# A change to a kernel

A Trainium2 kernel in Tile for eight cores. Each change is traced through the code before it is run; then its result is given, and at the end why.

## The inputs

From the reference program:

~~~python
D_MODEL = 2048
BATCH = 1
SEQ = 256
DEPTH = 2
N_HEADS = 16
HEAD_DIM = 128
N_KV_HEADS = 4
Q_GROUP = N_HEADS // N_KV_HEADS
ATT_WIDTH = N_HEADS * HEAD_DIM
KV_WIDTH = N_KV_HEADS * HEAD_DIM
MOBA_BLOCK = 256
MOBA_TOPK = 3
Q_CHUNK = 128
SWA_WINDOW = 128
SWA_BLOCK = 128
NUM_BUCKETS = 32
MAX_DISTANCE = 128
D_FF = 5504
CONV_WIDTH = 3
N_A_LAYERS = DEPTH // 2
N_B_LAYERS = DEPTH - N_A_LAYERS
ALPHA = (2.0 * DEPTH) ** 0.25
BETA = (8.0 * DEPTH) ** -0.25
LN_EPS = 1e-5
NEG = -1e30
kernel_name = "yoco_moba_swa_convffn_deepnorm"
_drawn_inputs = setup_float32
def setup_float32(seed: int = 0) -> dict:
    key = jax.random.key(0)
    ks = jax.random.split(key, 16)
    f32 = jnp.float32
    nrm = lambda k, shape, s: jax.random.normal(k, shape, f32) * s
    x = nrm(ks[0], (BATCH, SEQ, D_MODEL), 1.0)
    rel_bias = nrm(ks[1], (NUM_BUCKETS, N_HEADS), 0.5)
    qkv_scale = jnp.concatenate([jnp.ones((2 * ATT_WIDTH,), f32), jnp.full((ATT_WIDTH,), BETA, f32)])
    moba_w_qkv = nrm(ks[2], (N_A_LAYERS, D_MODEL, 3 * ATT_WIDTH), D_MODEL ** -0.5) * qkv_scale
    moba_w_o = nrm(ks[3], (N_A_LAYERS, ATT_WIDTH, D_MODEL), BETA * ATT_WIDTH ** -0.5)
    kv_scale = jnp.concatenate([jnp.ones((KV_WIDTH,), f32), jnp.full((KV_WIDTH,), BETA, f32)])
    swa_w_kv = nrm(ks[4], (D_MODEL, 2 * KV_WIDTH), D_MODEL ** -0.5) * kv_scale
    swa_w_q = nrm(ks[5], (N_B_LAYERS, D_MODEL, ATT_WIDTH), D_MODEL ** -0.5)
    swa_sinks = nrm(ks[6], (N_B_LAYERS, N_HEADS), 1.0)
    swa_w_o = nrm(ks[7], (N_B_LAYERS, ATT_WIDTH, D_MODEL), BETA * ATT_WIDTH ** -0.5)
    ffn_w_up = nrm(ks[8], (DEPTH, D_MODEL, 2 * D_FF), D_MODEL ** -0.5)
    ffn_conv_w = nrm(ks[9], (DEPTH, CONV_WIDTH, 2 * D_FF), CONV_WIDTH ** -0.5)
    ffn_conv_b = nrm(ks[10], (DEPTH, 2 * D_FF), 0.01)
    ffn_w_down = nrm(ks[11], (DEPTH, D_FF, D_MODEL), BETA * D_FF ** -0.5)
    ln_g = 1.0 + nrm(ks[12], (DEPTH, 2, D_MODEL), 0.02)
    ln_b = nrm(ks[13], (DEPTH, 2, D_MODEL), 0.02)
    return {"x": x, "rel_bias": rel_bias, "moba_w_qkv": moba_w_qkv, "moba_w_o": moba_w_o,
            "swa_w_kv": swa_w_kv, "swa_w_q": swa_w_q, "swa_sinks": swa_sinks, "swa_w_o": swa_w_o,
            "ffn_w_up": ffn_w_up, "ffn_conv_w": ffn_conv_w, "ffn_conv_b": ffn_conv_b,
            "ffn_w_down": ffn_w_down, "ln_g": ln_g, "ln_b": ln_b}
def setup_float32(seed=0):
    import zlib
    import numpy as np
    out = dict(_drawn_inputs(seed))
    spreads = {}
    factors = {'swa_sinks': 25.728, 'ffn_conv_b': 8.0, 'rel_bias': 2.822, 'swa_w_q': 2.747}
    for name, (base, spread) in spreads.items():
        noise = np.random.default_rng([zlib.crc32(name.encode()), seed]).standard_normal(out[name].shape)
        drawn = base * np.exp(spread * noise) if base else spread * noise
        out[name] = __import__('jax').numpy.asarray(drawn.astype(out[name].dtype))
    for name, factor in factors.items():
        out[name] = (out[name] * factor).astype(out[name].dtype)
    return out
def setup_inputs():
    return {k: jnp.asarray(v).astype(jnp.bfloat16) for k, v in setup_float32(0).items()}
~~~

## The kernel

This version passes the check below.

~~~python
import math
import ml_dtypes
import numpy as np
import concourse.bass as bass
from concourse import mybir
BF = mybir.dt.bfloat16
F32 = mybir.dt.float32
ACT = mybir.ActivationFunctionType
ALU = mybir.AluOpType
AX = mybir.AxisListType
GROUPS = [list(range(8))]
ALL8 = ("core_a", "core_b", "hbm")
D = 2048
KT = 16
HD = 128
DFF = 5504
CH = 688
ALPHA = 4.0 ** 0.25
EPS = 1e-5
NEG = -1e30
SCALE = HD ** -0.5
NV = 384
ORDER = "SAASAASAAAASAABBABABAAAABBBBBABSSSBABBBBABBAAAABAABAABAAAABBBBBBBBABABBAABBBABAABBAAABABAAABBABABAAAABBBBABBABBABAABAABAABAAABBBBBABAABBABBBAAABBABBABBBA"
def input_shard_spec():
    return {
        "rel_bias": (None, ALL8),
        "moba_w_o": (None, ALL8, None),
        "swa_w_q": (None, None, ALL8),
        "swa_sinks": (None, ALL8),
        "swa_w_o": (None, ALL8, None),
        "ffn_w_down": (None, ALL8, None),
    }
def _bucket(n):
    n = max(n, 0)
    if n < 16:
        return n
    big = 16 + int(np.float32(np.log(np.float32(n) / np.float32(16))) / np.float32(math.log(8.0)) * np.float32(16))
    return min(big, 31)
def _onehot():
    oh = np.zeros((33, 2, NV), np.float32)
    for i in range(NV):
        d = 255 - i
        oh[_bucket(d), :, i] = 1.0
        if d < 0:
            oh[32, :, i] = NEG
        if d >= 128:
            oh[32, 1, i] = NEG
    return oh.astype(ml_dtypes.bfloat16)
def kernel(tc, ins, outs):
    nc = tc.nc
    out = outs[0]
    V, S, T, G = nc.vector, nc.scalar, nc.tensor, nc.gpsimd
    cst_np = np.zeros((128, 3, 128), np.float32)
    cst_np[:, 0] = np.eye(128)
    for p in range(128):
        cst_np[p, 1, p % 16::16] = 1.0 / D
        cst_np[p // 16, 2, p] = 1.0
    cst_d = nc.inline_tensor(cst_np.astype(ml_dtypes.bfloat16), name="cst_d")
    oh_d = nc.inline_tensor(_onehot(), name="oh_d")
    skew_d = nc.dram_tensor("skew_d", [128, 4 * NV], BF, kind="Internal")
    with (
        tc.sbuf_pool(name="wt", bufs=1) as wt,
        tc.sbuf_pool(name="cst", bufs=1) as cst,
        tc.sbuf_pool(name="act", bufs=2) as sb,
        tc.psum_pool(name="ps", bufs=1) as ps,
    ):
        def up_ps(shape, name, dt=F32):
            return ps.tile(shape, dt, tag="up", bufs=2, name=name)
        def dn_ps(shape, name, dt=F32):
            return ps.tile(shape, dt, tag="dn", bufs=3, name=name)
        def at_ps(shape, name, dt=F32):
            return ps.tile(shape, dt, tag="att", bufs=3, name=name)
        pid = nc.sync.partition_id()
        chain = []
        def wload(o, i):
            ins_ = nc.sync.dma_start(out=o, in_=i)
            dep = 4 if len(chain) < 16 else 3
            if len(chain) >= dep:
                tc.add_manual_dep(
                    ins_.ins, chain[-dep].ins.name,
                    mybir.DependencyInfo(mybir.DependencyClass.Sync, mybir.DependencyReason.DATA),
                    reason="load pacing",
                )
            chain.append(ins_)
        scr0 = wt.tile([128, KT, CH], BF, tag="ug1", name="scr0")[:].rearrange("p k f -> p (k f)")
        scr1 = wt.tile([128, KT, CH], BF, tag="uv1", name="scr1")[:].rearrange("p k f -> p (k f)")
        cst3 = cst.tile([128, 3, 128], BF, name="cst3")
        nc.scalar.dma_start(out=cst3[:], in_=cst_d[:])
        ident = cst3[:, 0, :]
        sel = cst3[0:8, 2, :]
        oh = scr1[0:33, 3072:3072 + 2 * NV].rearrange("p (a n) -> p a n", a=2)
        nc.scalar.dma_start(out=oh, in_=oh_d[:])
        rb = cst.tile([33, 2], BF, name="rb")
        nc.scalar.dma_start(out=rb[0:32, :], in_=ins["rel_bias"][:, :])
        bindt = cst.tile([128, 128], F32, name="bindt")
        sink = cst.tile([128, 2], BF, name="sink")
        nc.scalar.dma_start(out=sink[:], in_=ins["swa_sinks"].broadcast_to([128, 2]))
        x = ins["x"]
        xtok = []
        xa = scr0[:, 0:D]
        wload(xa[:, 0:1024], x[0, 0:128, 0:1024])
        wload(xa[:, 1024:2048], x[0, 0:128, 1024:2048])
        xtok.append(xa)
        wqkv = ins["moba_w_qkv"][0].rearrange("(k p) f -> p k f", p=128)
        wq0 = wt.tile([128, KT, 256], BF, tag="wa", name="wq0")
        wk0 = wt.tile([128, KT, 256], BF, tag="wb", name="wk0")
        wv0 = wt.tile([128, KT, 256], BF, tag="wc", name="wv0")
        for nm, w_, base in (("q0", wq0, 0), ("k0", wk0, 2048), ("v0", wv0, 4096)):
            for k0 in (0, 4, 8, 12):
                wload(w_[:, k0:k0 + 4, :], wqkv[:, k0:k0 + 4, bass.ds(pid * 256 + base, 256)])
        xb = scr0[:, D:2 * D]
        def load_wo(src, tag, name):
            w = wt.tile([128, 2, D], BF, tag=tag, name=name)
            for h in range(2):
                for c0 in (0, 1024):
                    wload(w[:, h, c0:c0 + 1024], src[0, h * 128:(h + 1) * 128, c0:c0 + 1024])
            return w
        hres = [cst.tile([128, 256], BF, name=f"xres{hf}") for hf in range(2)]
        gb = cst.tile([128, 8, 256], BF, name="gb")
        crow = scr1[0:8, 0:2 * CH].rearrange("p (a n) -> p a n", a=2)
        gbrow = scr1[0:8, 4096:6144].rearrange("p (j i f) -> p j i f", j=2, i=4)
        def s_conv_w():
            nc.sync.dma_start(
                out=crow[0:6, :, :],
                in_=ins["ffn_conv_w"].rearrange("l j (g f) -> (l j) g f", g=2)[:, :, bass.ds(pid * CH, CH)],
            )
        def s_conv_b():
            nc.sync.dma_start(
                out=crow[6:8, :, :],
                in_=ins["ffn_conv_b"].rearrange("l (g f) -> l g f", g=2)[:, :, bass.ds(pid * CH, CH)],
            )
        def s_ln(j):
            nm = ("ln_g", "ln_b")[j]
            nc.sync.dma_start(out=gbrow[:, j], in_=ins[nm].rearrange("l i (c f) -> c (l i) f", c=8))
        def s_res(hf):
            nc.sync.dma_start(
                out=hres[hf][:],
                in_=x[0, bass.ds(pid * 16 + hf * 128, 16), :].rearrange("t (c f) -> c t f", c=8),
            )
        for c0 in (0, 1024):
            wload(xb[:, c0:c0 + 1024], x[0, 128:256, c0:c0 + 1024])
        xtok.append(xb)
        s_conv_w()
        wo0 = load_wo(ins["moba_w_o"], "wo0", "wo0")
        s_conv_b()
        small = [lambda: s_res(0), lambda: s_ln(0), lambda: s_ln(1), lambda: s_res(1)]
        def load_up(l):
            g = wt.tile([128, KT, CH], BF, tag=f"ug{l}", name=f"upg{l}")
            v = wt.tile([128, KT, CH], BF, tag=f"uv{l}", name=f"upv{l}")
            src = ins["ffn_w_up"][l].rearrange("(k p) f -> p k f", p=128)
            for c0, cn, ks in ((0, 256, 4), (256, 432, 2)):
                for w_, base in ((g, 0), (v, DFF)):
                    for k0 in range(0, KT, ks):
                        wload(w_[:, k0:k0 + ks, c0:c0 + cn], src[:, k0:k0 + ks, bass.ds(pid * CH + base + c0, cn)])
                        if small:
                            small.pop(0)()
            return g, v, wt.tile([128, KT, 128], BF, tag="wr", name=f"rem{l}")
        def load_down(l):
            a = wt.tile([128, 4, D], BF, tag="ug0" if l else "dn0a", name=f"dna{l}")
            b = wt.tile([128, 2, D], BF, tag="uv0" if l else "wc", name=f"dnb{l}")
            src = ins["ffn_w_down"][l]
            for k in range(4):
                for c0 in (0, 1024):
                    wload(a[:, k, c0:c0 + 1024], src[k * 128:(k + 1) * 128, c0:c0 + 1024])
            for c0 in (0, 1024):
                wload(b[0:112, 0, c0:c0 + 1024], src[512:624, c0:c0 + 1024])
            nc.gpsimd.memset(b[0:64, 1, :], 0.0)
            wload(b[64:128, 1, :], src[624:688, :])
            return a, b
        wup = [None, None]
        wdn = [None, None]
        wup[0] = load_up(0)
        wdn[0] = load_down(0)
        wq1 = wt.tile([128, KT, 256], BF, tag="wa", name="wq1")
        sq = ins["swa_w_q"][0].rearrange("(k p) f -> p k f", p=128)
        for k0 in (0, 4, 8, 12):
            wload(wq1[:, k0:k0 + 4, :], sq[:, k0:k0 + 4, :])
        wkv1 = wt.tile([128, 2, KT, HD], BF, tag="wb", name="wkv1")
        skv = ins["swa_w_kv"].rearrange("(k p) f -> p k f", p=128)
        kvh = pid // 2
        for j in range(2):
            for k0 in (0, 4, 8, 12):
                wload(wkv1[:, j, k0:k0 + 4, :], skv[:, k0:k0 + 4, bass.ds(kvh * HD + j * 512, HD)])
        wo1 = load_wo(ins["swa_w_o"], "wo0", "wo1")
        wup[1] = load_up(1)
        wdn[1] = load_down(1)
        mhalf = cst.tile([128, 1], F32, name="mhalf")
        warm = cst.tile([128, 1], BF, name="warm")
        rbx = cst.tile([33, 2, 128], BF, name="rbx")
        vrep = scr1[:, 1536:1536 + 4 * NV].rearrange("p (a n) -> p a n", a=4)
        biast = cst.tile([128, 4, 256], BF, name="biast")
        scal = cst.tile([128, 11, 8], F32, name="scal")
        recv = [cst.tile([128, 8, 256], BF, name=f"recv{h}") for h in range(2)]
        hT = [cst.tile([128, 8, 256], BF, name=f"hT{h}") for h in range(2)]
        qTs = [cst.tile([128, 2, 128], BF, name=f"qT{h}") for h in range(2)]
        kTs = [cst.tile([128, 2, 256], BF, name="kT0"), cst.tile([128, 1, 256], BF, name="kT1")]
        vts = [cst.tile([128, 2, 256], BF, name="vt0"), cst.tile([128, 2, 128], BF, name="vt1")]
        ubuf = [cst.tile([128, 11, 130], BF, name=f"ub{h}") for h in range(2)]
        gact = [cst.tile([128, 6, 128], BF, name=f"ga{h}") for h in range(2)]
        xT = [scr0[:, (2 + h) * D:(3 + h) * D].rearrange("p (k t) -> p k t", k=KT) for h in range(2)]
        def g_setup():
            yield "s_init"
            V.memset(rb[32:33, :], 1.0)
            V.memset(mhalf[:], -0.5)
            V.tensor_copy(bindt[:], cst3[:, 1, :])
            V.memset(ubuf[0][:, :, 0:2], 0.0)
            for h in range(2):
                G.memset(gact[h][:], 0.0)
            V.tensor_copy(rbx[:], rb[:].unsqueeze(2).broadcast_to([33, 2, 128]))
            yield "s_vps"
            for l in range(2):
                for h in range(2):
                    p_ = at_ps([128, NV], "vps")
                    T.matmul(p_[:], lhsT=rbx[:, h, :], rhs=oh[:, l, :], start=True, stop=True)
                    V.tensor_copy(vrep[:, 2 * l + h, :], p_[:])
            yield "s_skew"
            nc.scalar.dma_start(out=skew_d[:, :], in_=vrep.rearrange("p a b -> p (a b)"))
            yield "s_bias"
            ap = bass.AP(skew_d[:, :].tensor, 127, [[4 * NV - 1, 128], [NV, 4], [1, 256]])
            nc.scalar.dma_start(out=biast[:], in_=ap)
            yield "s_cps"
            cps = at_ps([128, 11, 8], "cps", BF)
            for i in range(5):
                n = 112 if i == 4 else 128
                for gi in range(2):
                    T.transpose(cps[0:n, 2 * i + gi, :], crow[:, gi, i * 128:i * 128 + n], ident[0:8, 0:8])
            for gi in range(2):
                T.transpose(cps[64 * gi:64 * gi + 64, 10, :], crow[:, gi, 624:688], ident[0:8, 0:8])
            for s0, s1, n in ((0, 8, 128), (8, 10, 112), (10, 11, 128)):
                V.tensor_copy(scal[0:n, s0:s1, :], cps[0:n, s0:s1, :])
            for j in range(2):
                yield "s_gps"
                for i in range(2):
                    p_ = at_ps([128, 512], "gps")
                    T.matmul(p_[:], lhsT=sel, rhs=gbrow[:, j, 2 * i:2 * i + 2, :].rearrange("p a f -> p (a f)"), start=True, stop=True)
                    S.copy(gb[:, 4 * j + 2 * i:4 * j + 2 * i + 2, :], p_[:].rearrange("p (a f) -> p a f", a=2))
        def src(l, hf, k):
            if l == 0:
                return xT[hf][:, k, :]
            return hT[hf][:, :, k * 16:(k + 1) * 16]
        def ksrc(hf, k):
            return hT[hf][:, :, k * 16:(k + 1) * 16]
        done = set()
        def g_xT(hf):
            for b in range(4):
                yield "xT"
                p_ = dn_ps([128, 4, 128], "xtp", BF)
                for j in range(4):
                    k = b * 4 + j
                    T.transpose(p_[:, j, :], xtok[hf][:, k * 128:(k + 1) * 128], ident)
                if b % 2 == 0:
                    V.tensor_copy(xT[hf][:, b * 4:b * 4 + 4, :], p_[:])
                else:
                    S.copy(xT[hf][:, b * 4:b * 4 + 4, :], p_[:])
        def g_proj(l, hf):
            wq = wq0 if l == 0 else wq1
            nk = 2 if l == 0 else 1
            qp = at_ps([128, 2, 128], "qp")
            for h in range(2):
                yield "q"
                for k in range(KT):
                    T.matmul(qp[:, h, :], lhsT=wq[:, k, h * 128:(h + 1) * 128], rhs=src(l, hf, k), start=k == 0, stop=k == KT - 1)
            S.copy(qTs[hf][:], qp[:])
            S.activation(warm[:], bindt[:, 0:1], ACT.Exp)
            kp = at_ps([128, nk, 128], "kp")
            for h in range(nk):
                yield "k"
                for k in range(KT):
                    w_ = wk0[:, k, h * 128:(h + 1) * 128] if l == 0 else wkv1[:, 0, k, :]
                    T.matmul(kp[:, h, :], lhsT=w_, rhs=src(l, hf, k), start=k == 0, stop=k == KT - 1)
            V.tensor_copy(kTs[l][:, :, hf * 128:(hf + 1) * 128], kp[:])
            yield "v"
            vp = at_ps([128, nk * 128], "vp")
            for k in range(KT):
                if l == 0:
                    T.matmul(vp[:], lhsT=src(l, hf, k), rhs=wv0[:, k, :], start=k == 0, stop=k == KT - 1)
                else:
                    T.matmul(vp[:], lhsT=wkv1[:, 1, k, :], rhs=src(l, hf, k), start=k == 0, stop=k == KT - 1)
            if l == 0:
                S.copy(vts[l][:, hf, :], vp[:])
            else:
                vT = sb.tile([128, 128], BF, tag="vT", name="vT")
                S.copy(vT[:], vp[:])
                vT_[hf] = vT
        vT_ = [None, None]
        def g_attn(l, hf, res):
            nb = hf + 1
            nk = nb * 128
            ext = l
            yield "sp"
            if hf:
                assert ("v", l, 0) in done
            sp = at_ps([128, 2, nk], "sp")
            for h in range(2):
                T.matmul(sp[:, h, :], lhsT=qTs[hf][:, h, :], rhs=kTs[l][:, h if l == 0 else 0, 0:nk], start=True, stop=True)
            L = sb.tile([128, 2, 257], F32, tag="L", bufs=1, name="L")
            nmx = sb.tile([128, 2], F32, tag="nmx", name="nmx")
            P = sb.tile([128, 2, 257], BF, tag="P", name="P")
            sm = sb.tile([128, 2], F32, tag="sm", name="sm")
            rs = sb.tile([128, 2], F32, tag="rs", name="rs")
            P2 = sb.tile([128, 2, 256], BF, tag="P2", name="P2")
            if ext:
                V.tensor_copy(L[:, :, nk:nk + 1], sink[:].unsqueeze(2))
            for h in range(2):
                V.scalar_tensor_tensor(L[:, h, 0:nk], sp[:, h, :], SCALE, biast[:, 2 * l + h, 256 - nk:256], ALU.mult, ALU.add)
            for h in range(2):
                V.tensor_reduce(nmx[:, h:h + 1], L[:, h, 0:nk + ext], AX.X, ALU.max, negate=True)
            for h in range(2):
                S.activation(P[:, h, 0:nk + ext], L[:, h, 0:nk + ext], ACT.Exp, bias=nmx[:, h:h + 1], accum_out=sm[:, h:h + 1])
            for h in range(2):
                V.reciprocal(rs[:, h:h + 1], sm[:, h:h + 1])
                V.tensor_scalar(P2[:, h, 0:nk], P[:, h, 0:nk], rs[:, h:h + 1], None, ALU.mult)
            if l == 1:
                yield "vtp"
                vtp = at_ps([128, 128], "vtp", BF)
                T.transpose(vtp[:], vT_[hf][:], ident)
                V.tensor_copy(vts[l][:, hf, :], vtp[:])
            done.add(("v", l, hf))
            yield "tp"
            tp = at_ps([128, 2, nb, 128], "tp", BF)
            for h in range(2):
                for b in range(nb):
                    T.transpose(tp[:, h, b, :], P2[:, h, b * 128:(b + 1) * 128], ident)
            PT = sb.tile([128, 2, 2, 128], BF, tag="PT", name="PT")
            V.tensor_copy(PT[:, :, 0:nb, :], tp[:])
            yield "op"
            op = at_ps([128, 2, 128], "op")
            for h in range(2):
                for b in range(nb):
                    v_ = vts[l][:, b, h * 128:(h + 1) * 128] if l == 0 else vts[l][:, b, :]
                    T.matmul(op[:, h, :], lhsT=v_, rhs=PT[:, h, b, :], start=b == 0, stop=b == nb - 1)
            oT = sb.tile([128, 2, 128], BF, tag="oT", name="oT")
            S.copy(oT[:], op[:])
            res.append(oT)
        def g_contract(cc, sem, hf, lhs, rhs, ks, label):
            part = sb.tile([128, D], BF, tag="big", name="part")
            inc = 0
            for n in range(8):
                if n % 2 == 0:
                    yield label
                p_ = dn_ps([128, 256], "dnp")
                for k in ks:
                    T.matmul(p_[:], lhsT=lhs(k), rhs=rhs(k, n), start=k == ks[0], stop=k == ks[-1])
                if n % 2 == 0:
                    V.tensor_copy(part[:, n * 256:(n + 1) * 256], p_[:])
                else:
                    S.copy(part[:, n * 256:(n + 1) * 256], p_[:])
                if n % 4 == 3:
                    c = n // 4
                    inc += cc.remote_dma_broadcast_einops(
                        recv[hf][64 * c:64 * c + 64], part[:, c * 1024:(c + 1) * 1024], remote_sem=sem,
                        rearrange="R (S t) (c f) -> S (c t) R f", sizes=dict(c=4),
                    )
            cc.wait_inc(sem, inc, acquire=[recv[hf][:]])
        def g_norm(cc, sem, hf, ln, last):
            yield "red"
            rv = recv[hf]
            t4 = sb.tile([128, 4, 256], BF, tag="t4", bufs=1, name="t4")
            V.tensor_tensor(t4[:], rv[:, 0:4, :], rv[:, 4:8, :], ALU.add)
            t2 = sb.tile([128, 2, 256], BF, tag="t2", bufs=1, name="t2")
            V.tensor_tensor(t2[:], t4[:, 0:2, :], t4[:, 2:4, :], ALU.add)
            red = sb.tile([128, 256], F32, tag="red", bufs=1, name="red")
            V.tensor_tensor(red[:], t2[:, 0, :], t2[:, 1, :], ALU.add)
            y = sb.tile([128, 256], F32, tag="y", name="y")
            st = sb.tile([128, 2], F32, tag="st", name="st")
            V.scalar_tensor_tensor(y[:], hres[hf][:], ALPHA, red[:], ALU.mult, ALU.add, accum_out=st[:, 0:1])
            S.activation(t2[:, 0, :], y[:], ACT.Square, accum_out=st[:, 1:2])
            yield "mp"
            mp = at_ps([128, 3], "mp")
            T.matmul(mp[:, 0:2], lhsT=bindt[:], rhs=st[:], start=True, stop=True)
            var = sb.tile([128, 2], F32, tag="var", name="var")
            V.tensor_scalar(var[:, 0:1], mp[:, 0:1], mp[:, 0:1], -1.0, ALU.mult, ALU.mult)
            V.tensor_scalar(var[:, 1:2], var[:, 0:1], mp[:, 1:2], EPS, ALU.add, ALU.add)
            rstd = sb.tile([128, 1], F32, tag="rstd", name="rstd")
            G.tensor_tensor(rstd[:], var[:, 1:2], mhalf[:], ALU.pow)
            z = sb.tile([128, 256], F32, tag="z", name="z")
            V.scalar_tensor_tensor(z[:], y[:], mp[:, 0:1], gb[:, ln, :], ALU.subtract, ALU.mult)
            hb = sb.tile([128, 256], BF, tag="hb", name="hb")
            V.scalar_tensor_tensor(hb[:], z[:], rstd[:], gb[:, 4 + ln, :], ALU.mult, ALU.add)
            if last:
                fin = hT[hf][:].rearrange("p r f -> p (r f)")
                inc = cc.remote_dma_broadcast_einops(fin, hb[:], remote_sem=sem, repeat="R (c t) f -> S (R t) (c f)", sizes=dict(c=8))
                cc.wait_inc(sem, inc, acquire=[hT[hf][:]])
                yield "out"
                for i, e_ in enumerate((nc.sync, nc.scalar)):
                    e_.dma_start(out=out[0, hf * 128 + 64 * i:hf * 128 + 64 * i + 64, :], in_=fin[64 * i:64 * i + 64])
                return
            yield "ltp"
            tp = at_ps([128, 2, 128], "ltp", BF)
            for j in range(2):
                T.transpose(tp[:, j, :], hb[:, j * 128:(j + 1) * 128], ident)
            snd = sb.tile([128, 256], BF, tag="snd", name="snd")
            sv = snd[:].rearrange("p (c j t) -> p j c t", c=8, j=2)
            tv = tp[:].rearrange("p j (c t) -> p j c t", c=8)
            V.tensor_copy(sv, tv)
            inc = cc.remote_dma_broadcast_einops(hT[hf][:], snd[:], remote_sem=sem, repeat="R p f -> S p R f")
            cc.wait_inc(sem, inc, acquire=[hT[hf][:]])
            yield "hres"
            hf32 = sb.tile([128, 256], F32, tag=f"hr{hf}", bufs=1, name="hf32")
            V.scalar_tensor_tensor(hf32[:], z[:], rstd[:], gb[:, 4 + ln, :], ALU.mult, ALU.add)
            hres[hf] = hf32
        def g_up(l, hf):
            g, v, rm = wup[l]
            ub = ubuf[hf]
            ga = gact[hf]
            wc = lambda s, j, n: scal[0:n, s, 3 * l + j:3 * l + j + 1]
            bc = lambda s, n: scal[0:n, s, 6 + l:7 + l]
            for i in (0, 1, 2, 3, 5, 4):
                n = 112 if i == 4 else 128
                slots = (2 * i, 2 * i + 1) if i < 5 else (10,)
                if hf == 0 and i == 3:
                    assert l == 0 or ("up", 0, 1) in done
                    V.tensor_copy(rm[:, :, 0:64], g[:, :, 624:688])
                    V.tensor_copy(rm[:, :, 64:128], v[:, :, 624:688])
                p_ = up_ps([128, 2, 128], "upp")
                for j, s in enumerate(slots):
                    yield f"u{i}"
                    for k in range(KT):
                        lh = rm[:, k, :] if i == 5 else (g, v)[j][:, k, i * 128:i * 128 + n]
                        T.matmul(p_[0:n, j, :], lhsT=lh, rhs=ksrc(hf, k), start=k == 0, stop=k == KT - 1)
                s0, s1 = slots[0], slots[-1] + 1
                if hf == 1:
                    assert ("up", l, 0, i) in done
                    V.tensor_copy(ub[0:n, s0:s1, 0:2], ubuf[0][0:n, s0:s1, 128:130])
                elif l == 1:
                    assert ("up", 0, 1, i) in done
                S.copy(ub[0:n, s0:s1, 2:130], p_[0:n, 0:len(slots), :])
                cv = []
                for j, s in enumerate(slots):
                    t = sb.tile([128, 128], BF, tag=f"cv{j}", name="cv")
                    S.activation(t[0:n], p_[0:n, j, :], ACT.Identity, scale=wc(s, 2, n), bias=bc(s, n))
                    cv.append(t)
                for d in (1, 0):
                    for j, s in enumerate(slots):
                        V.scalar_tensor_tensor(cv[j][0:n], ub[0:n, s, d:d + 128], wc(s, d, n), cv[j][0:n], ALU.mult, ALU.add)
                gl = sb.tile([128, 128], BF, tag="gl", name="gl")
                if i == 5:
                    S.activation(gl[64:128], cv[0][0:64], ACT.Gelu_apprx_tanh)
                    V.tensor_tensor(ga[64:128, 5, :], cv[0][64:128], gl[64:128], ALU.mult)
                else:
                    S.activation(gl[0:n], cv[0][0:n], ACT.Gelu_apprx_tanh)
                    V.tensor_tensor(ga[0:n, i, :], cv[1][0:n], gl[0:n], ALU.mult)
                done.add(("up", l, hf, i))
            done.add(("up", l, hf))
        def g_down(cc, sem, l, hf):
            a, b = wdn[l]
            ga = gact[hf]
            def lhs(k):
                return ga[0:112, 4, :] if k == 4 else ga[:, k, :]
            def rhs(k, n):
                c = slice(n * 256, (n + 1) * 256)
                if k < 4:
                    return a[:, k, c]
                return b[0:112, 0, c] if k == 4 else b[:, 1, c]
            yield from g_contract(cc, sem, hf, lhs, rhs, (0, 1, 2, 3, 5, 4), "d")
        def g_wo(cc, sem, l, hf, oT):
            w = wo0 if l == 0 else wo1
            yield from g_contract(cc, sem, hf, lambda k: oT[:, k, :], lambda k, n: w[:, k, n * 256:(n + 1) * 256], (0, 1), "w")
        def g_stream(cc, hf, sems):
            yield from g_xT(hf)
            for l in range(2):
                yield from g_proj(l, hf)
                res = []
                yield from g_attn(l, hf, res)
                yield from g_wo(cc, next(sems), l, hf, res[0])
                yield from g_norm(cc, next(sems), hf, 2 * l, False)
                yield from g_up(l, hf)
                yield from g_down(cc, next(sems), l, hf)
                yield from g_norm(cc, next(sems), hf, 2 * l + 1, l == 1)
        with tc.collective(
            replica_groups=GROUPS, shared_outs=[t[:] for t in (*recv, *hT)], sems=16
        ) as cc:
            sl = list(cc.sems)
            E_ = mybir.EngineType
            with tc.manual_schedule(engines={E_.PE, E_.Activation, E_.DVE, E_.Pool}):
                gens = [g_stream(cc, 0, iter(sl[:8])), g_stream(cc, 1, iter(sl[8:])), g_setup()]
                for g_ in gens:
                    next(g_)
                for ch in ORDER:
                    next(gens["ABS".index(ch)], None)
~~~

## The check

Each version is built for the chip and then run in the instruction-level simulator with its race detector on. The run must end, and the outputs must be finite and agree with the reference within bounds. A version can fail by a data race, a semaphore race, a deadlock, NaN or inf, wrong values, a read of memory that it has not written, or a refusal by the build. The simulator fills memory that was never written with NaN and refuses most reads of bytes that still belong to an earlier tile. Tile gives a tile its slot at its first write; tiles of one tag take their slots in the order in which the code first writes them, while other ready work may be reordered; a deadlock over slots is found when the kernel is built.

## Change 1, to the kernel above

~~~diff
--- before.py
+++ after.py
@@ -20,7 +20,7 @@
 NEG = -1e30
 SCALE = HD ** -0.5
 NV = 384
-ORDER = "SAASAASAAAASAABBABABAAAABBBBBABSSSBABBBBABBAAAABAABAABAAAABBBBBBBBABABBAABBBABAABBAAABABAAABBABABAAAABBBBABBABBABAABAABAABAAABBBBBABAABBABBBAAABBABBABBBA"
+ORDER = "AAAAASSASSAAAABBBBAABAAAABBBABBSSSBABBABBBAABAABAABAAAAABABBBBBBBABBABBAABBABABABAABABBAAABABABABAAAABBABBABBABBBAAAABAAABAAABAABBBBBABBBABBBAABBABBABABB"
 def input_shard_spec():
     return {
         "rel_bias": (None, ALL8),
@@ -74,7 +74,7 @@
         chain = []
         def wload(o, i):
             ins_ = nc.sync.dma_start(out=o, in_=i)
-            dep = 4 if len(chain) < 16 else 3
+            dep = 3 if len(chain) < 14 else 4
             if len(chain) >= dep:
                 tc.add_manual_dep(
                     ins_.ins, chain[-dep].ins.name,
@@ -84,14 +84,14 @@
             chain.append(ins_)
         scr0 = wt.tile([128, KT, CH], BF, tag="ug1", name="scr0")[:].rearrange("p k f -> p (k f)")
         scr1 = wt.tile([128, KT, CH], BF, tag="uv1", name="scr1")[:].rearrange("p k f -> p (k f)")
+        oh = scr1[0:33, 3072:3072 + 2 * NV].rearrange("p (a n) -> p a n", a=2)
+        nc.scalar.dma_start(out=oh, in_=oh_d[:])
+        rb = cst.tile([33, 2], BF, name="rb")
+        nc.scalar.dma_start(out=rb[0:32, :], in_=ins["rel_bias"][:, :])
         cst3 = cst.tile([128, 3, 128], BF, name="cst3")
         nc.scalar.dma_start(out=cst3[:], in_=cst_d[:])
         ident = cst3[:, 0, :]
         sel = cst3[0:8, 2, :]
-        oh = scr1[0:33, 3072:3072 + 2 * NV].rearrange("p (a n) -> p a n", a=2)
-        nc.scalar.dma_start(out=oh, in_=oh_d[:])
-        rb = cst.tile([33, 2], BF, name="rb")
-        nc.scalar.dma_start(out=rb[0:32, :], in_=ins["rel_bias"][:, :])
         bindt = cst.tile([128, 128], F32, name="bindt")
         sink = cst.tile([128, 2], BF, name="sink")
         nc.scalar.dma_start(out=sink[:], in_=ins["swa_sinks"].broadcast_to([128, 2]))
@@ -101,20 +101,6 @@
         wload(xa[:, 0:1024], x[0, 0:128, 0:1024])
         wload(xa[:, 1024:2048], x[0, 0:128, 1024:2048])
         xtok.append(xa)
-        wqkv = ins["moba_w_qkv"][0].rearrange("(k p) f -> p k f", p=128)
-        wq0 = wt.tile([128, KT, 256], BF, tag="wa", name="wq0")
-        wk0 = wt.tile([128, KT, 256], BF, tag="wb", name="wk0")
-        wv0 = wt.tile([128, KT, 256], BF, tag="wc", name="wv0")
-        for nm, w_, base in (("q0", wq0, 0), ("k0", wk0, 2048), ("v0", wv0, 4096)):
-            for k0 in (0, 4, 8, 12):
-                wload(w_[:, k0:k0 + 4, :], wqkv[:, k0:k0 + 4, bass.ds(pid * 256 + base, 256)])
-        xb = scr0[:, D:2 * D]
-        def load_wo(src, tag, name):
-            w = wt.tile([128, 2, D], BF, tag=tag, name=name)
-            for h in range(2):
-                for c0 in (0, 1024):
-                    wload(w[:, h, c0:c0 + 1024], src[0, h * 128:(h + 1) * 128, c0:c0 + 1024])
-            return w
         hres = [cst.tile([128, 256], BF, name=f"xres{hf}") for hf in range(2)]
         gb = cst.tile([128, 8, 256], BF, name="gb")
         crow = scr1[0:8, 0:2 * CH].rearrange("p (a n) -> p a n", a=2)
@@ -137,13 +123,28 @@
                 out=hres[hf][:],
                 in_=x[0, bass.ds(pid * 16 + hf * 128, 16), :].rearrange("t (c f) -> c t f", c=8),
             )
+        wqkv = ins["moba_w_qkv"][0].rearrange("(k p) f -> p k f", p=128)
+        wq0 = wt.tile([128, KT, 256], BF, tag="wa", name="wq0")
+        wk0 = wt.tile([128, KT, 256], BF, tag="wb", name="wk0")
+        wv0 = wt.tile([128, KT, 256], BF, tag="wc", name="wv0")
+        small = [s_conv_w, s_conv_b, lambda: s_ln(0), lambda: s_ln(1)]
+        for nm, w_, base in (("q0", wq0, 0), ("k0", wk0, 2048), ("v0", wv0, 4096)):
+            for k0 in (0, 4, 8, 12):
+                wload(w_[:, k0:k0 + 4, :], wqkv[:, k0:k0 + 4, bass.ds(pid * 256 + base, 256)])
+                if small and base:
+                    small.pop(0)()
+        xb = scr0[:, D:2 * D]
+        def load_wo(src, tag, name):
+            w = wt.tile([128, 2, D], BF, tag=tag, name=name)
+            for h in range(2):
+                for c0 in (0, 1024):
+                    wload(w[:, h, c0:c0 + 1024], src[0, h * 128:(h + 1) * 128, c0:c0 + 1024])
+            return w
         for c0 in (0, 1024):
             wload(xb[:, c0:c0 + 1024], x[0, 128:256, c0:c0 + 1024])
         xtok.append(xb)
-        s_conv_w()
         wo0 = load_wo(ins["moba_w_o"], "wo0", "wo0")
-        s_conv_b()
-        small = [lambda: s_res(0), lambda: s_ln(0), lambda: s_ln(1), lambda: s_res(1)]
+        small = [lambda: s_res(0), lambda: s_res(1)]
         def load_up(l):
             g = wt.tile([128, KT, CH], BF, tag=f"ug{l}", name=f"upg{l}")
             v = wt.tile([128, KT, CH], BF, tag=f"uv{l}", name=f"upv{l}")
@@ -201,20 +202,23 @@
         def g_setup():
             yield "s_init"
             V.memset(rb[32:33, :], 1.0)
-            V.memset(mhalf[:], -0.5)
-            V.tensor_copy(bindt[:], cst3[:, 1, :])
-            V.memset(ubuf[0][:, :, 0:2], 0.0)
-            for h in range(2):
-                G.memset(gact[h][:], 0.0)
             V.tensor_copy(rbx[:], rb[:].unsqueeze(2).broadcast_to([33, 2, 128]))
             yield "s_vps"
             for l in range(2):
                 for h in range(2):
                     p_ = at_ps([128, NV], "vps")
                     T.matmul(p_[:], lhsT=rbx[:, h, :], rhs=oh[:, l, :], start=True, stop=True)
-                    V.tensor_copy(vrep[:, 2 * l + h, :], p_[:])
+                    if h == 0:
+                        V.tensor_copy(vrep[:, 2 * l + h, :], p_[:])
+                    else:
+                        S.copy(vrep[:, 2 * l + h, :], p_[:])
             yield "s_skew"
             nc.scalar.dma_start(out=skew_d[:, :], in_=vrep.rearrange("p a b -> p (a b)"))
+            V.memset(mhalf[:], -0.5)
+            V.tensor_copy(bindt[:], cst3[:, 1, :])
+            V.memset(ubuf[0][:, :, 0:2], 0.0)
+            for h in range(2):
+                G.memset(gact[h][:], 0.0)
             yield "s_bias"
             ap = bass.AP(skew_d[:, :].tensor, 127, [[4 * NV - 1, 128], [NV, 4], [1, 256]])
             nc.scalar.dma_start(out=biast[:], in_=ap)
~~~

### Trace

**Step 1. Hunks in order.**
- `ORDER`: changes the interleaving of streams A, B and S. It touches every instruction on PE, Activation, DVE and Pool, the tags "dn", "att" and "up", and the asserts on `done`.
- `wload`: the pacing depth becomes 3 below 14 loads, then 4. It touches only the manual dependencies between sync-queue loads.
- `oh` and `rb` load before `cst3`, on the scalar queue. It touches `scr1[0:33, 3072:3840]`, `rb` and `cst3`.
- The `wqkv` block moves below the `s_*` definitions, and four small loads now ride on the K-weight loads. It touches `crow`, `gbrow` and tags "wa", "wb", "wc".
- `s_conv_w()` and `s_conv_b()` leave their old places, and the second `small` keeps only the two `s_res` calls.
- `g_setup`: `mhalf`, `bindt`, `ubuf[0][:, :, 0:2]` and `gact` move from the "s_init" piece to the "s_skew" piece, and half of the `vrep` evacuations go to `S.copy`.

**Step 2. What one letter runs.** Before the loop, `next(g_)` takes each generator to its first yield, without a body: A and B stand at "xT" with b = 0, and S stands at "s_init". Each letter then runs the code after the current yield up to the next one. Thus the first S runs the "s_init" body, the second the "s_vps" body, and the third the "s_skew" body.

**Step 3. First trips of the new order.** The string begins `AAAAASSASS`.
- A1 runs xT b = 0, A2 b = 1, A3 b = 2.
- A4 runs xT b = 3, enters `g_proj` and stops at "q" with h = 0. Nothing has been emitted there yet.
- A5 emits the sixteen matmuls of h = 0 and stops at "q" with h = 1.
- S1 emits `V.memset(rb[32:33, :], 1.0)` and the `rbx` copy, then stops at "s_vps".
- S2 emits the four vps matmuls and four evacuations, then stops at "s_skew".
- A6 emits the matmuls of h = 1, then `S.copy(qTs[hf][:], qp[:])`, then `S.activation(warm[:], bindt[:, 0:1], ACT.Exp)`, and stops at "k".
- S3 emits the skew DMA and after it `V.tensor_copy(bindt[:], cst3[:, 1, :])`.

**Step 4. Who writes `bindt` before A6 reads it?** `bindt` is `cst.tile([128, 128], F32, name="bindt")`, and its only write in the printed code is that `V.tensor_copy`. It now stands after `yield "s_skew"`, so it is emitted at S3, the ninth letter. The read in A6 is the eighth letter.

Could a dependency make the read follow the write anyway? Dependencies are taken from the accesses traced so far. At A6 there is no earlier write, so no read-after-write edge exists; the later copy becomes a write after a read and must follow the activation. The order is therefore fixed the wrong way round, and no timing can repair it.

Does another owner's data sit in those bytes? Pool `cst` has one buffer per tag and `bindt` has its own name, so nothing initialises it. A tile gets its slot at its first write, so at this read it has none. Either way the read finds bytes that nothing has written.

The earlier order opened `SAASAAS...`: S1 ran "s_init", which then held the `bindt` copy, before any A reached the activation. The move and the new order together remove that.

**Step 5. Does the value matter?** `warm` is read by nobody, so the NaN would not reach `out`. The fault is the read itself, which the check rejects. For `mp`, `bindt` is read as `lhsT` only in "mp", far after S3, so no second fault arises from that.

**Step 6. The other moved writes.**
- `mhalf` is read in `G.tensor_tensor(rstd[:], ..., mhalf[:], ALU.pow)`, in the "mp" body, after A's attention; S3 is before it.
- `ubuf[0][:, :, 0:2]` is read first by the convolution of A in `g_up`; S3 precedes it too.
- `gact` is zeroed before `g_up` writes it. Rows 0:64 of slot 5 are then zero when `ga[:, 5, :]` is read against the zeroed `b[0:64, 1, :]`.

None of these is read in the first nine letters, so the emission at S3 covers them.

**Step 7. The new `S.copy` to `vrep`.** ScalarE reads `p_` in PSUM as fp32 and writes bf16 to SBUF, which is legal. Slices `2 * l + h` are distinct: 0 and 2 by DVE, 1 and 3 by ScalarE. The skew DMA follows both in the code and reads all four, so Tile has writers on both engines to order it against. The tag "att" has three slots and at S2 `qp` holds one; four `vps` tiles cycle through the other two, each freed by its evacuation, so none waits on `qp`.

**Step 8. Small loads in the K-weight loop.** `if small and base` skips base 0; for base 2048 the four trips pop conv_w, conv_b, ln(0), ln(1); for 4096 the list is empty. Ranges in `scr1`: `crow` 0 to 1376, `vrep` 1536 to 3072, `oh` 3072 to 3840, `gbrow` 4096 to 6144, below 16 × 688 = 11008. They do not overlap. Readers `cps` and `gps` come in S5 to S7, after these writes in the code. In `load_up(0)` the two `s_res` calls are popped in the first two trips, so `hres` is written before "red".

**Step 9. Pacing and the scalar queue.** With depth 3, load 3 depends on load 0; with depth 4 from load 14, load 14 depends on load 10. Every edge points backwards, so no cycle arises among these edges. `rb[0:32]` from DMA and `rb[32:33]` from DVE are disjoint, and the `rbx` copy follows both.

**Step 10. The rest of `ORDER`.** The first B letters follow A9 and only run xT, so B's "sp" stands well behind A's. The later asserts on `done` were not walked letter by letter. A break there would stop the build, but nothing in the opening suggests one.

**Step 11. Weighing.** The finding of step 4 holds on every schedule: the eighth letter reads `bindt`, whose only write is emitted at the ninth. The activation cannot be ordered behind that copy. The forecast is a failure by a read of memory never written, whether reported when the tile is read without a slot or in the simulator. A NaN report through `warm`, or a builder refusal, is the less likely label.

Verdict before the run: it reads memory that it has not written, or goes out of bounds (chance of passing: 4 in 100).

### Result

The version read memory that it had not written, or went out of bounds.

~~~text
concourse.bass_interp.WorkerFailure: Worker process crashed during simulation: 1 (exit code 1), 2 (exit code 1), 3 (exit code 1), 4 (exit code 1), 5 (exit code 1), 6 (exit code 1), 7 (exit code 1), 8 (exit code 1)
Worker 1 raised RuntimeError: Attempt to read data for sbuf tensor bindt_115 (id: 10) accessed memory that's uninitialized
(The other workers' errors are in this exception's `raised`, and on stderr.)
~~~

## Trying a fix

Step 4 found it: the tensor bindt_115 of the message is `bindt`, read by the `warm` activation in the eighth letter and first written in the ninth. The copy must be emitted by the seventh; placed last in the "s_vps" body, it still leaves the bias chain first.

~~~diff
--- before.py
+++ after.py
@@ -213,8 +213,8 @@
                     else:
                         S.copy(vrep[:, 2 * l + h, :], p_[:])
+            V.tensor_copy(bindt[:], cst3[:, 1, :])
             yield "s_skew"
             nc.scalar.dma_start(out=skew_d[:, :], in_=vrep.rearrange("p a b -> p (a b)"))
             V.memset(mhalf[:], -0.5)
-            V.tensor_copy(bindt[:], cst3[:, 1, :])
             V.memset(ubuf[0][:, :, 0:2], 0.0)
             for h in range(2):
~~~

The seventh letter now emits the copy, so the activation of the eighth waits for it. The copy needs only `cst3`, which A's transposes already need, and adds no tile. `biast` is written at the tenth letter and read at the fourteenth; the last three S letters precede A's "mp". What remains is a fault later in `ORDER` that the early stop hid; the build's asserts already held. Chance of passing: 88 in 100.

The patched version passed the check.

The run confirms that the early read was the fault and that no later one stops the check; the patched version was not run on a chip. It cures the fault. "must be emitted by the seventh" is too strong: the eighth piece could write it before the activation. "leaves the bias chain first" holds for the `vrep` evacuations; the skew DMA is now emitted after the copy, so for `bindt` alone the deferral past that DMA is given up. The "s_init" body would also do.

## Why change 1 failed

The deciding order comes from the code: each letter emits one piece. Tile takes the dependencies of a read only from accesses traced before it.

In the passing kernel the copy stood in the "s_init" piece and S was the first letter, so it preceded the sixth A, then the ninth letter. Of these two edits neither alone sufficed: with the copy moved but the old `ORDER`, the third S is the seventh letter, still before the sixth A; with the new `ORDER` but the copy left in "s_init", the first S is the sixth letter, still before the eighth.

On a chip, not run, the activation would take stale bytes, but no printed line reads `warm`, and the later "mp" matmul uses `bindt` after the copy. So only the checker objects.

The trace in hindsight. The forecast was right; step 4 decided it.

Step 10 is false in "The first B letters follow A9": five As, one between the S pairs, then four more make ten As before the first B.

Step 4's "at this read it has none" did not stop the build: the simulator raised the error on a placed tensor, so the build went through.

Step 7's claim that the `vps` tiles "cycle through the other two" slots was a guess about slot choice, and step 10 left the later asserts unwalked. The patched version, which moves one line and keeps `ORDER`, passed, so neither stops the build.

To carry over. When an initialising write moves to a later generator piece, or the interleaving string changes, check by counting letters that the write of each buffer concerned is still emitted before its first read, including throwaway reads such as the one into `warm`.
